# A change to a kernel

A Trainium2 kernel in raw Bass. Each change is traced through the code before it is run; then its result is given, and at the end why.

## The inputs

From the reference program:

~~~python
D_MODEL = 1024
BATCH = 1
SEQ = 512
DEPTH = 2
N_A_LAYERS = DEPTH // 2
N_B_LAYERS = DEPTH - N_A_LAYERS
D_FF = 4 * D_MODEL
NORM_EPS = 1e-6
NEG = -1e30
DIFF_HEAD_DIM = 64
DIFF_HEADS = D_MODEL // (2 * DIFF_HEAD_DIM)
Q_BLOCK = 128
REL_BUCKETS = 32
REL_MAX_DIST = 128
REL_HEADS = 2 * DIFF_HEADS
NSA_HEAD_DIM = 64
NSA_HEADS = D_MODEL // NSA_HEAD_DIM
NSA_KV_HEADS = 4
NSA_GROUP = NSA_HEADS // NSA_KV_HEADS
CMP_LEN = 32
CMP_STRIDE = 16
CMP_HIDDEN = 256
SLC_LEN = 64
SLC_TOPK = 16
SLC_FORCED_LOCAL = 2
FORCE_BONUS = 1e4
WINDOW = 512
NSA_Q_BLOCK = 32
NSA_IN_COLS = NSA_HEADS * NSA_HEAD_DIM + 3 * NSA_HEADS
KV_COLS = 6 * NSA_KV_HEADS * NSA_HEAD_DIM
DEPTH_2 = 1
D_MIX = D_MODEL
SSD_WIDTH = D_MIX // 2
SSD_HEAD_DIM = 64
SSD_HEADS = SSD_WIDTH // SSD_HEAD_DIM
SSD_GROUPS = 2
SSD_STATE = 128
SSD_CONV = 4
SSD_CHUNK = 128
ATTN_WIDTH = D_MIX // 4
ATTN_HEAD_DIM = 64
ATTN_HEADS = ATTN_WIDTH // ATTN_HEAD_DIM
ATTN_BLOCK = 128
CONV_KERNEL = 31
N_EXPERT_GROUPS = 4
def setup_inputs(seed=0):
    out = dict(first_inputs(seed))
    for name, value in second_inputs(seed + 1).items():
        if name != "x":
            out[name + "_2"] = value
    return out
def setup_inputs(seed=0):
    import zlib
    import numpy as np
    out = dict(_drawn_inputs(seed))
    spreads = {}
    factors = {'attn_norm': 4.241,
     'a_subln': 5.806,
     'kv_ada_b': 6.801,
     'kv_norm': 8.0,
     'cmp_pos': 4.323,
     'norm_mix_g_2': 5.763,
     'ssd_conv_b_2': 6.833,
     'ssd_d_2': 64.0,
     'ssd_norm_g_2': 8.0,
     'fox_f_bias_2': 48.872,
     'fox_norm_g_2': 8.0,
     'cm_conv_b_2': 8.0,
     'cm_ln_g_2': 8.0,
     'cm_ln_b_2': 8.0,
     'norm_ffn_g_2': 5.463,
     'b_router_group_2': 8.0,
     'b_router_expert_2': 8.0,
     'final_norm_g_2': 8.287}
    for name, (base, spread) in spreads.items():
        noise = np.random.default_rng([zlib.crc32(name.encode()), seed]).standard_normal(out[name].shape)
        drawn = base * np.exp(spread * noise) if base else spread * noise
        out[name] = __import__('jax').numpy.asarray(drawn.astype(out[name].dtype))
    for name, factor in factors.items():
        out[name] = (out[name] * factor).astype(out[name].dtype)
    return out
~~~

## The kernel

This version passes the check below. Parts that the changes do not touch are left out, as marked.

~~~python
import math
from contextlib import ExitStack
import numpy as np
import concourse.bass as bass
from concourse import mybir
F32 = mybir.dt.float32
I32 = mybir.dt.int32
U32 = mybir.dt.uint32
ACT = mybir.ActivationFunctionType
ALU = mybir.AluOpType
AX = mybir.AxisListType
P = 128
T = 512
NT = T // P
# ... lines 15 to 20 left out
HD = 64
SCALE = HD ** -0.5
# ... lines 23 to 25 left out
NSA_G, NSA_R = 4, 4
N_CMP = 31
SSD_HEADS = 8
EXPERTS, EGROUPS, EPG = 32, 4, 8
D_EXP = 512
OVER = 9
# ... lines 32 to 65 left out
CON = {}
def con_plan():
# ... lines 68 to 74 stand in the diff
N_CON = con_plan()
class Chain:
    def __init__(self, eng, sem, base=0):
        self.eng, self.sem, self.base, self.n = eng, sem, base, 0
    def link(self, ins):
        self.n += 1
        ins.then_inc(self.sem, 1)
        self.eng.wait_ge(self.sem, self.base + self.n)
    def round(self, it, per_round, start=0):
        self.base, self.n = start + it * per_round, 0
# ... lines 85 to 103 left out
def con(m, name, rows=P):
    at, n = CON[name]
    return m.con[0:rows, at:at + n]
# ... lines 107 to 144 left out
def phase_start(nc, m):
    at, n = STREAM["ada_a"]
    with Phase(nc) as ph:
        sem = ph.sem
        small, xin, sig, cs, chn, acc_ready, row_sum, mod_done, bias_mm, bias_sb, lamc, sqd, summed, rooted = (
            sem(s) for s in ("small", "xin", "sig", "cs", "chn", "acc_ready", "row_sum", "mod_done",
                             "bias_mm", "bias_sb", "lamc", "sqd", "summed", "rooted"))
        sg = m.big[:, 8192:8208]
        rb = m.big[0:16, 8256:8256 + 640]
        acc = m.big[:, 0:1024].rearrange("p (b n) -> p b n", b=2)
        lamt = m.big[:, 9000:9000 + 256]
        with nc.Block(no_gpsimd_drain=True) as block:
            @block.sync
            def _(sp):
                load_stream(m, sp, 0, 1)
                sp.dma_start(m.vec[:], m.d_vec).then_inc(small, 16)
                sp.dma_start(m.con[:], m.d_con).then_inc(small, 16)
                load_stream(m, sp, 1, RING)
                sp.dma_start(m.xT[:], m.d_x.rearrange("(k p) t -> p k t", p=P)).then_inc(xin, 16)
# ... lines 164 to 170 stand in the diff
                act.activation(sg, m.vec[:, 0:16], ACT.Exp, scale=-1.0).then_inc(sig, 1)
                act.wait_ge(lamc, 4)
# ... lines 173 to 177 left out
                act.activation(m.rs[:], m.ps[:, 2, :], ACT.Sqrt, bias=m.eps[:, 0:1], scale=1.0 / D).then_inc(rooted, 1)
            @block.vector
            def _(dve):
# ... lines 181 to 185 left out
                c1.link(dve.memset(rb[:, 512:640], NEG))
# ... lines 187 to 200 left out
                dve.tensor_copy(rb[:, 0:512], m.ps[0:16, 0, :]).then_inc(bias_sb, 3)
# ... lines 202 to 240 left out
    return dve.tensor_tensor(out.rearrange("p (i q) -> p i q", i=NT), con(m, "ident")[:, None, :].to_broadcast([P, NT, P]),
                             st[:, :, None].to_broadcast([P, NT, P]), ALU.mult)
# ... lines 243 to 251 left out
def square_rows(m, act, sq, scale, j, freed, sqd):
# ... lines 253 to 256 left out
    else:
        act.activation(sq.at(j), m.xT[:, j, :], ACT.Square, scale=scale[:, j:j + 1]).then_inc(sqd, 1)
# ... lines 259 to 273 left out
def phase_norm(nc, m, tag, outs):
    src, tiles = m.xT, KT
    with Phase(nc) as ph:
# ... lines 277 to 280 left out
        with nc.Block(no_gpsimd_drain=True) as block:
# ... lines 282 to 306 left out
            def _(dve):
                c1 = Chain(dve, chn)
                for j, (gain, scale, shift, out) in enumerate(outs):
                    g = m.gain[:, j * 8:j * 8 + tiles]
                    if scale is None:
                        c1.link(dve.tensor_copy(g, gain))
                    else:
                        c1.link(dve.scalar_tensor_tensor(g, scale, 1.0, gain, ALU.add, ALU.mult))
# ... lines 315 to 322 left out
                c1.link(dve.tensor_tensor(own, m.ps[:, 0, :].rearrange("p (i q) -> p i q", i=NT),
                                          con(m, "ident")[:, None, :].to_broadcast([P, NT, P]), ALU.mult))
                inverse_rms_rows(m, summed, KT // 2, dve, c1, m.st[:, 0:NT], own, D, var_in, rt)
                diagonal(m, dve, m.rs[:], m.st[:, 0:NT]).then_inc(spread, 1)
                dve.wait_ge(spread_ok, 1)
                for j, (gain, scale, shift, out) in enumerate(outs):
                    for k in range(tiles):
                        dve.scalar_tensor_tensor(out[:, k, :], src[:, k, :], m.gain[:, j * 8 + k:j * 8 + k + 1],
                                                 m.ps[:, 1, :], ALU.mult, ALU.mult).then_inc(scaled, 1)
def phase_diff(nc, m):
    at, _ = STREAM["diff"]
    b = m.big
    take = lambda o, n: b[:, o:o + n]
    qs = take(0, 1024).rearrange("p (s t) -> p s t", s=2)
# ... lines 337 to 339 left out
    ex = take(3584, 2560).rearrange("p (m n) -> p m n", m=2)
    aT = take(6144, 1280)
    rel = take(7424, 2048).rearrange("p (s m n) -> p s m n", s=2, m=2)
# ... lines 343 to 345 left out
    mx, sm, rc, ng = st[:, 0:8], st[:, 8:16], st[:, 16:24], st[:, 24:32]
    off = [0, 128, 384, 768]
    koff = [0, 512, 896, 1152]
    ident = con(m, "ident")
    with Phase(nc) as ph:
        sem = ph.sem
        (proj, q_sb, k_sb, v_sb, score, biased, negged, expd, recs, part1, comb, tr, tr_sb, vtr, v_tok, pv, o_sb,
         acc_ready, row_sum, mod_done, rel_in0, rel_in1, chn, hs, h_ok) = (
            sem(s) for s in ("proj", "q_sb", "k_sb", "v_sb", "score", "biased", "negged", "expd", "recs", "part1",
# ... lines 355 to 364 left out
        with nc.Block(no_gpsimd_drain=True) as block:
            @block.sync
            def _(sp):
                sp.wait_ge(m.rel_out, 16)
                def load_rel(h, s):
                    for mm in range(2):
                        sp.dma_start(rel[:, s, mm, :], m.rel_tab(2 * h + mm)).then_inc(rel_in[s], 16)
# ... lines 372 to 387 left out
            def _(pe):
# ... lines 389 to 400 left out
                def v_rows(h, s):
                    pe.wait_ge(v_sb, h + 1)
                    pe.wait_ge(q_sb, h + 1)
                    for i in range(NT):
                        last = pe.transpose(m.ps[:, 2, i * P:(i + 1) * P], vs[:, i * P:(i + 1) * P], ident)
                    last.then_inc(vtr, 1)
                def step(h, s, half, last_head):
                    pe.wait_ge(k_sb, h + 1)
                    for mm in range(2):
# ... lines 410 to 416 stand in the diff
                        project(h + 1, 1 - s, half + s)
                    pe.wait_ge(acc_ready, h + 1)
                    pe.wait_ge(mod_done, h + 1)
                    sum_rows(m, pe, acc[:, s, :], m.ps[:, 7, 0:4], 4).then_inc(row_sum, 1)
                    for kt in range(NT):
                        pe.wait_ge(comb, 4 * h + 4)
                        if kt >= 2:
# ... lines 424 to 430 stand in the diff
                    pe.wait_ge(tr_sb, 4 * h + 4)
                    pe.wait_ge(v_tok, h + 1)
# ... lines 433 to 453 left out
                both(pe, step)
            @block.scalar
            def _(act):
                def evac(h, s):
                    act.wait_ge(proj, 3 * h + 1)
                    act.activation(qs[:, s, :], m.ps[:, 2, :], ACT.Copy, scale=SCALE).then_inc(q_sb, 1)
                    act.wait_ge(proj, 3 * h + 3)
                    act.activation(vs, m.ps[:, 4, :], ACT.Copy).then_inc(v_sb, 1)
                def v_evac(h, s):
                    act.wait_ge(vtr, h + 1)
                    act.activation(vt[:, s, :], m.ps[:, 2, :], ACT.Copy).then_inc(v_tok, 1)
                def step(h, s, half, last_head):
                    for mm in range(2):
                        act.wait_ge(negged, 2 * h + mm + 1)
                        for i in range(NT):
                            e = ex[:, mm, off[i]:off[i] + (i + 1) * P]
                            act.activation(e, e, ACT.Exp, bias=ng[:, 4 * mm + i:4 * mm + i + 1],
                                           accum_out=sm[:, 4 * mm + i:4 * mm + i + 1]).then_inc(expd, 1)
                    if not last_head:
                        evac(h + 1, 1 - s)
                    for kt in (0, 1):
# ... lines 475 to 477 left out
                        act.activation(aT[:, koff[kt]:koff[kt] + T - kt * P], m.ps[:, 5 + kt % 2, 0:T - kt * P],
                                       ACT.Copy).then_inc(tr_sb, 1)
# ... lines 480 to 482 left out
                    act.activation(oT[:, bass.ds(h, 1), :].rearrange("p o t -> p (o t)"), m.ps[:, 3, :],
                                   ACT.Copy).then_inc(o_sb, 1)
# ... lines 485 to 489 left out
            def _(dve):
# ... lines 491 to 494 left out
                def step(h, s, half, last_head):
                    c1.round(h, 7)
                    dve.wait_ge(rel_in[s], 32 * (half + 1))
                    for mm in range(2):
                        for i in range(NT):
                            dve.wait_ge(score, 8 * h + 4 * mm + i + 1)
                            dve.sem_inc(m.turn, 1)
                            w = (i + 1) * P
                            dve.tensor_tensor_reduce(ex[:, mm, off[i]:off[i] + w], m.ps[:, i % 2, 0:w],
                                                     rel[:, s, mm, T - w:T], 1.0, -3.0e38, ALU.add, ALU.max,
                                                     mx[:, 4 * mm + i:4 * mm + i + 1]).then_inc(biased, 1)
                        dve.wait_ge(biased, 8 * h + 4 * mm + 4)
# ... lines 507 to 509 left out
                    dve.reciprocal(rc, sm).then_inc(recs, 1)
                    dve.wait_ge(recs, 2 * h + 1)
                    dve.tensor_scalar(rc[:, 4:8], rc[:, 4:8], m.lam[:, 3:4], None, ALU.mult).then_inc(recs, 1)
                    dve.wait_ge(recs, 2 * h + 2)
                    for i in range(NT):
# ... lines 515 to 517 left out
                        dve.scalar_tensor_tensor(e0, e1, rc[:, 4 + i:5 + i], e0, ALU.mult, ALU.add).then_inc(comb, 1)
# ... lines 519 to 528 left out
                    dve.tensor_tensor(m.mod0[:, bass.ds(16 + 4 * h, 4)], m.ps[:, 7, 0:4],
                                      fl(m, "ada_b0")[:, bass.ds(16 + 4 * h, 4)], ALU.add).then_inc(mod_done, 1)
# ... lines 531 to 537 left out
            def _(pool):
                def step(h, s, half, last_head):
                    pool.wait_ge(recs, 2 * h + 1)
                    for i in range(NT):
                        e0 = ex[:, 0, off[i]:off[i] + (i + 1) * P]
                        pool.tensor_tensor(e0, e0, rc[:, i:i + 1].to_broadcast([P, (i + 1) * P]), ALU.mult).then_inc(part1, 1)
                both(pool, step)
def phase_residual(nc, m, name, actT, gate, gains):
    at, n = STREAM[name]
    sq = Squares(m, 0)
    with Phase(nc) as ph:
        sem = ph.sem
        mm, added, sqd, freed, summed, rooted = (sem(x) for x in ("mm", "added", "sqd", "freed", "summed", "rooted"))
        with nc.Block(no_gpsimd_drain=True) as block:
# ... lines 552 to 555 left out
            def _(pe):
                for c in range(2):
# ... lines 558 to 560 left out
                    for j in range(4):
# ... lines 562 to 564 left out
                        last.then_inc(mm, 1)
                    pe.wait_ge(mm, 4 * c + 4)
# ... lines 567 to 573 left out
            def _(act):
# ... lines 575 to 578 left out
                act.activation(m.rs[:], m.ps[:, 0, :], ACT.Sqrt, bias=m.eps[:, 0:1], scale=1.0 / D).then_inc(rooted, 1)
            @block.vector
            def _(dve):
                for j, (gain, scale) in enumerate(gains):
                    dve.scalar_tensor_tensor(m.gain[:, 8 * j:8 * j + 8], scale, 1.0, gain, ALU.add, ALU.mult)
                for j in range(8):
                    if j >= 2:
                        add_squares(dve, sq, j - 1, sqd, freed)
                    dve.wait_ge(mm, j + 1)
# ... lines 588 to 591 left out
def phase_headnorm(nc, m):
    with Phase(nc) as ph:
        sem = ph.sem
        sq_even, sq_odd, summed, var_in, rooted, spread, spread_ok, chn, done = (sem(s) for s in (
# ... lines 596 to 598 left out
        with nc.Block(no_gpsimd_drain=True) as block:
# ... lines 600 to 614 left out
            def _(dve):
# ... lines 616 to 622 left out
                for h in range(8):
                    dve.wait_ge(spread_ok, h + 1)
                    dve.scalar_tensor_tensor(m.oT[:, h, :], m.oT[:, h, :], m.gain[:, 0:1], bank(h),
                                             ALU.mult, ALU.mult).then_inc(done, 1)
def phase_mlp(nc, m, name1, name2, shift, gate, cvec, mod_out, mod_bias, width, gains, inner=None):
# ... lines 628 to 631 left out
    def modulations(dve, c1, j, n, it, acc_ready, row_sum, mod_done):
# ... lines 633 to 638 left out
        dve.tensor_tensor(mod_out[:, bass.ds(tiles * j, tiles)], m.ps[:, 7, 0:tiles],
                          mod_bias[:, bass.ds(tiles * j, tiles)], ALU.add).then_inc(mod_done, 1)
# ... lines 641 to 644 left out
    with Phase(nc) as ph:
        sem = ph.sem
        mm, relu, sq, acc_ready, row_sum, mod_done, chn, zeroed, hs, h_ok = (sem(s) for s in (
            "mm", "relu", "sq", "acc_ready", "row_sum", "mod_done", "chn", "zeroed", "hs", "h_ok"))
        outs = [(shift, m.hT)]
        with nc.Block(no_gpsimd_drain=True) as block:
            @block.gpsimd
            def _(pool):
# ... lines 653 to 656 left out
                for d, b0, b1 in ((m.d_xs, 0, BLOCKS + OVER), (m.d_ys, BLOCKS, BLOCKS + OVER)):
                    for h in range(2):
                        pool.dma_start(d[b0 * P:b1 * P, h * T:(h + 1) * T].rearrange("(b p) n -> p b n", p=P),
                                       m.zero[:, None, :].to_broadcast([P, b1 - b0, T])).then_inc(m.zfill, 16)
# ... lines 661 to 664 left out
            def _(pe):
                pe.sem_inc(relu, 4)
                pe.sem_inc(mod_done, 1)
                with pe.Fori(0, 4) as it:
                    for c in range(2):
# ... lines 670 to 672 left out
                        for j in range(4):
# ... lines 674 to 679 left out
                            last.then_inc(mm, 1)
                        pe.wait_ge(mm, 8 * it + 4 * c + 4)
# ... lines 682 to 686 left out
            def _(act):
                act.sem_inc(sq, 2)
                shift_rows(act, outs, hs, h_ok)
                with act.Fori(0, 4) as it:
                    for c in range(8):
                        act.wait_ge(mm, 8 * it + c + 1)
# ... lines 693 to 708 left out
    with Phase(nc) as ph:
        sem = ph.sem
        mm, used, added, acc_ready, row_sum, mod_done, chn, sqd, freed, sqd2, freed2, summed, rooted = (
            sem(s) for s in ("mm", "used", "added", "acc_ready", "row_sum", "mod_done", "chn", "sqd", "freed", "sqd2",
                             "freed2", "summed", "rooted"))
        with nc.Block(no_gpsimd_drain=True) as block:
# ... lines 715 to 718 left out
            def _(pe):
                for half in range(2):
                    for c in range(4):
# ... lines 722 to 726 left out
                        for j in range(4):
# ... lines 728 to 732 left out
                            if c == 3:
                                last.then_inc(mm, 1)
# ... lines 735 to 741 left out
                        if c == 3:
                            pe.wait_ge(mm, 4 * half + 4)
# ... lines 744 to 764 left out
            def _(act):
# ... lines 766 to 772 left out
                act.activation(m.rs[:], m.ps[:, 1, :], ACT.Sqrt, bias=bias, scale=1.0 / D).then_inc(rooted, 1)
# ... lines 774 to 778 left out
            def _(dve):
                c1 = Chain(dve, chn)
                for half in range(2):
                    for c in range(4):
# ... lines 783 to 794 left out
                        if c == 3:
                            for j in range(4):
# ... lines 797 to 801 left out
                                dve.wait_ge(mm, f + 1)
# ... lines 803 to 816 left out
def phase_cmp(nc, m):
# ... lines 818 to 824 left out
    with Phase(nc) as ph:
        sem = ph.sem
        kv, split, posd, fc, zeroed, act1, kc, vc, gl, done, hs, h_ok = (sem(s) for s in (
# ... lines 828 to 836 left out
        with nc.Block(no_gpsimd_drain=True) as block:
# ... lines 838 to 845 left out
            def _(pe):
# ... lines 847 to 861 left out
                last.then_inc(gl, 1)
# ... lines 863 to 865 left out
                for s in range(2):
# ... lines 867 to 869 left out
                    for h in range(2):
                        for j in range(16):
                            pe.wait_ge(posd, 16 * s + j + 1)
                            last = pe.matmul(m.ps[:, 2 * s + h, 0:124], w[:, j, h * P:(h + 1) * P], rp[:, s, j, :, :],
                                             start=(j == 0), stop=(j == 15))
# ... lines 875 to 880 stand in the diff
                    last = pe.matmul(m.ps[:, 5, 0:P], w2k[:, h * P:(h + 1) * P], hid[:, 0, h, :, :],
                                     start=(h == 0), stop=(h == 1))
                last.then_inc(kc, 1)
                pe.wait_ge(act1, 5)
# ... lines 885 to 889 left out
            @block.scalar
            def _(act):
                shift_rows(act, outs, hs, h_ok)
                copies(act, lambda o, i: act.activation(o, i, ACT.Copy), 1)
                act.wait_ge(gl, 1)
                act.activation(m.gates, m.ps[:, 4, 0:192], ACT.Sigmoid).then_inc(act1, 1)
                act.wait_ge(zeroed, 2)
                for i in range(4):
                    act.wait_ge(fc, i + 1)
                    act.activation(hid[:, i // 2, i % 2, :, 0:N_CMP],
                                   m.ps[:, i, 0:124].rearrange("p (g n) -> p g n", g=NSA_G),
                                   ACT.Gelu_apprx_tanh).then_inc(act1, 1)
            @block.vector
            def _(dve):
# ... lines 904 to 906 left out
                pos = fl(m, "cmp_pos")
                for s in range(2):
# ... lines 909 to 914 stand in the diff
                dve.wait_ge(zeroed, 2)
                for r in range(NSA_R):
                    dve.tensor_copy(m.vbd.rearrange("p (g n) -> p g n", g=NSA_G)[32 * r:32 * r + 32, :, r * HD:(r + 1) * HD],
                                    m.ps[0:32, 6, 0:256].rearrange("p (g n) -> p g n", g=NSA_G)).then_inc(done, 1)
def phase_nsa(nc, m):
    at, _ = STREAM["nsa"]
    b = m.big
    take = lambda o, n: b[:, o:o + n]
    hkv = m.hkv
    qs = take(4096, 1024).rearrange("p (s t) -> p s t", s=2)
# ... lines 925 to 927 left out
    ex = take(7168, 2560).rearrange("p (s n) -> p s n", s=2)
    aT = take(9728, 2560).rearrange("p (s n) -> p s n", s=2)
    rel = take(12288, 2048).rearrange("p (r n) -> p r n", r=NSA_R)
    pcT = take(14336, 512)
    t = m.tmp
    cs = t[:, 0:512].rearrange("p (i r n) -> p i r n", i=NT, r=NSA_R)
    kcg, vbg = t[:, 512:544], t[:, 544:800]
    gg = t[:, 800:848].rearrange("p (i n) -> p i n", i=NT)
    mx = t[:, 848:856].rearrange("p (s i) -> p s i", s=2)
    ng = t[:, 856:864].rearrange("p (s i) -> p s i", s=2)
# ... lines 938 to 944 stand in the diff
    g4 = lambda a: a.rearrange("p (i r) -> p i r", i=NT)
    with Phase(nc) as ph:
        sem = ph.sem
        (proj, q_sb, k_sb, v_sb, score, biased, negged, expd, scaled, tr, tr_sb, vtr, v_tok, pv, omm, o_sb,
         kcg_in, cscore, cmax, cexp, cready, ctr, pct_sb, ggs, chn) = (
            sem(s) for s in ("proj", "q_sb", "k_sb", "v_sb", "score", "biased", "negged", "expd", "scaled", "tr",
# ... lines 951 to 957 left out
        with nc.Block(no_gpsimd_drain=True) as block:
            @block.sync
            def _(sp):
                for r in range(NSA_R):
                    sp.dma_start(rel[:, r, :], m.rel_tab(r)).then_inc(rel_in[r], 16)
                with sp.Fori(0, NSA_G - 1) as g:
# ... lines 964 to 969 left out
                    for r in range(NSA_R):
                        sp.wait_ge(biased, 32 * g + 8 * r + 8)
                        sp.dma_start(rel[:, r, :], m.rel_tab(4 * g + 4 + r)).then_inc(rel_in[r], 16)
                load_stream(m, sp, at + 4 * NSA_G, at + 4 * NSA_G + RING)
            @block.gpsimd
            def _(pool):
                def step(g, last):
                    pool.wait_ge(omm, 2 * g + 1)
                    pool.tensor_copy(kcg, m.kcT[:, bass.ds(32 * g, 32)]).then_inc(kcg_in, 1)
                    pool.tensor_copy(vbg, m.vbd[:, bass.ds(256 * g, 256)]).then_inc(kcg_in, 1)
# ... lines 980 to 982 left out
            def _(pe):
# ... lines 984 to 996 left out
                def v_rows(g):
                    pe.wait_ge(v_sb, 2 * g + 2)
                    for i in range(NT):
                        last = pe.transpose(m.ps[:, 4, i * P:(i + 1) * P], vT[:, i * P:(i + 1) * P], ident)
                    last.then_inc(vtr, 1)
                def cmp_scores(g):
                    pe.wait_ge(q_sb, 2 * g + 2)
                    pe.wait_ge(kcg_in, 2 * g + 2)
                    pe.wait_ge(pct_sb, g + 1)
                    for h in range(2):
                        for i in range(NT):
                            for r in (h, h + 2):
                                last = pe.matmul(m.ps[:, 7, (4 * i + r) * 32:(4 * i + r + 1) * 32],
                                                 qs[64 * h:64 * h + 64, r // 2, i * P:(i + 1) * P],
# ... lines 1011 to 1013 left out
                def scores(g, u):
                    r, br = u // 2, u % 2
                    h = 64 * (r % 2)
                    if u == 0:
                        pe.wait_ge(q_sb, 2 * g + 2)
                        pe.wait_ge(k_sb, 4 * g + 4)
                        pe.wait_ge(v_sb, 2 * g + 2)
# ... lines 1021 to 1027 stand in the diff
                    n = 32 * g + 4 * u
                    if u == 0:
                        pe.wait_ge(v_tok, g + 1)
                    pe.wait_ge(scaled, n + 4)
                    for kt in range(NT):
                        if kt >= 2:
# ... lines 1034 to 1040 stand in the diff
                        pe.wait_ge(o_sb, 2 * g + u // 4 + 1)
                    o = 64 * (r % 2)
                    for kt in range(NT):
                        last = pe.matmul(m.ps[o:o + 64, 6, kt * P:T], vt[:, kt, br * HD:(br + 1) * HD],
                                         aT[:, u % 2, koff[kt]:koff[kt] + T - kt * P],
                                         start=(br == 0 and kt == 0), stop=False, skip_group_check=True)
# ... lines 1047 to 1052 left out
                def step(g, last_group):
                    for u in range(8):
# ... lines 1055 to 1058 left out
                            project(g + 1, g + 1)
                        if u == 2:
                            pe.wait_ge(cready, g + 1)
                            for i in range(NT):
                                last = pe.transpose(m.ps[:, 7, i * P:(i + 1) * P],
                                                    cs[:, i, :, :].rearrange("p r n -> p (r n)"), ident)
                            last.then_inc(ctr, 1)
                        apply(g, u)
                    if not last_group:
                        v_rows(g + 1)
                        cmp_scores(g + 1)
# ... lines 1070 to 1078 left out
            @block.scalar
            def _(act):
                def evac(g):
                    for j in range(2):
                        act.wait_ge(proj, 4 * g + 1 + j)
                        act.activation(qs[:, j, :], m.ps[:, j, :], ACT.Copy, scale=SCALE).then_inc(q_sb, 1)
                    for j in range(2):
                        act.wait_ge(proj, 4 * g + 3 + j)
                        act.activation(vT[64 * j:64 * j + 64, :], m.ps[64:128, 2 + j, :], ACT.Copy).then_inc(v_sb, 1)
                def v_evac(g):
                    act.wait_ge(vtr, g + 1)
                    act.activation(vt[:, :, :], m.ps[:, 4, :].rearrange("p (k n) -> p k n", k=NT),
                                   ACT.Copy).then_inc(v_tok, 1)
                def exps(g, u):
                    act.wait_ge(negged, 8 * g + u + 1)
                    for i in range(NT):
                        e = ex[:, u % 2, off[i]:off[i] + (i + 1) * P]
                        act.activation(e, e, ACT.Exp, bias=ng[:, u % 2, i:i + 1],
                                       accum_out=sm[:, u % 2, i:i + 1]).then_inc(expd, 1)
                def step(g, last_group):
                    for u in range(8):
# ... lines 1100 to 1102 left out
                        if u == 3:
                            act.wait_ge(ctr, g + 1)
                            act.wait_ge(omm, 2 * g + 1)
                            act.activation(pcT, m.ps[:, 7, :], ACT.Copy).then_inc(pct_sb, 1)
                        for kt in (0, 1):
# ... lines 1108 to 1110 left out
                            act.activation(aT[:, u % 2, koff[kt]:koff[kt] + T - kt * P],
                                           m.ps[:, 4 + kt % 2, 0:T - kt * P], ACT.Copy).then_inc(tr_sb, 1)
# ... lines 1113 to 1118 left out
                        if u == 1:
                            act.wait_ge(cmax, g + 1)
                            act.activation(cs[:, :, :, :], cs[:, :, :, :], ACT.Exp).then_inc(cexp, 1)
                        if u % 4 == 3:
                            p2 = u // 4
                            act.wait_ge(omm, 2 * g + p2 + 2)
                            act.activation(m.oT[:, bass.ds(2 * g + p2, 1), :].rearrange("p o t -> p (o t)"),
                                           m.ps[:, 6, :], ACT.Copy).then_inc(o_sb, 1)
# ... lines 1127 to 1131 left out
            def _(dve):
# ... lines 1133 to 1137 left out
                def bias(g, u):
                    r, br = u // 2, u % 2
                    if br == 0:
                        dve.wait_ge(rel_in[r], 16 * g + 16)
                    for i in range(NT):
# ... lines 1143 to 1145 left out
                        dve.tensor_tensor_reduce(ex[:, u % 2, off[i]:off[i] + w], m.ps[:, i, 0:w],
                                                 rel[:, r, T - w:T], 1.0, -3.0e38, ALU.add, ALU.max,
                                                 mx[:, u % 2, i:i + 1]).then_inc(biased, 1)
# ... lines 1149 to 1162 stand in the diff
                        if u < 7:
                            bias(g, u + 1)
# ... lines 1165 to 1173 left out
                        if u == 0:
                            dve.wait_ge(cscore, 2 * g + 2)
                            neg = con(m, "cmp_neg").rearrange("p (i o n) -> p i o n", i=NT, o=1)
                            c1.link(dve.tensor_tensor(cs, m.ps[:, 7, :].rearrange("p (i r n) -> p i r n", i=NT, r=NSA_R),
                                                      neg.to_broadcast([P, NT, NSA_R, 32]), ALU.add))
                            c1.link(dve.tensor_reduce(g4(cm), cs, AX.X, ALU.max))
                            dve.tensor_tensor(cs, cs, g4(cm)[:, :, :, None].to_broadcast([P, NT, NSA_R, 32]),
                                              ALU.subtract).then_inc(cmax, 1)
                        if u == 1:
# ... lines 1183 to 1185 left out
                            ok = con(m, "cmp_ok").rearrange("p (i o n) -> p i o n", i=NT, o=1)
                            c1.link(dve.tensor_tensor(g4(cw), g4(cw), gg.rearrange("p i (r b) -> p i r b", b=3)[:, :, :, 0],
                                                      ALU.mult))
                            dve.tensor_tensor(cs, cs, ok.to_broadcast([P, NT, NSA_R, 32]), ALU.mult).then_inc(ggs, 1)
# ... lines 1190 to 1210 left out
def phase_mix_in(nc, m):
# ... lines 1212 to 1222 left out
    with Phase(nc) as ph:
# ... lines 1224 to 1230 left out
        with nc.Block(no_gpsimd_drain=True) as block:
# ... lines 1232 to 1276 left out
            def _(act):
                shift_rows(act, outs, hs, h_ok)
                for n in range(20):
# ... lines 1280 to 1283 left out
                    if n < 4:
                        act.activation(sg[:, n - 2, :], src, ACT.Sigmoid).then_inc(read_a, 1)
                    elif n < 12:
                        act.activation(raw[:, n - 4, 3:515], src, ACT.Copy).then_inc(read_a, 1)
                    elif n < 16:
                        act.activation(zs[:, n - 12, :], src, ACT.Silu).then_inc(read_a, 1)
                    else:
                        act.activation(q[:, n - 16, :], src, ACT.Copy, scale=SCALE).then_inc(read_a, 1)
# ... lines 1292 to 1296 left out
                act.activation(v[:, :, :], m.ps[:, 6:8, :].rearrange("p b (i n) -> p (b i) n", i=2),
                               ACT.Copy).then_inc(vread, 1)
# ... lines 1299 to 1340 left out
def phase_decay(nc, m):
# ... lines 1342 to 1346 left out
    with Phase(nc) as ph:
        sem = ph.sem
        ready, expd, chn, summed, ac = (sem(s) for s in ("ready", "expd", "chn", "summed", "ac"))
        with nc.Block(no_gpsimd_drain=True) as block:
# ... lines 1351 to 1359 left out
            def _(dve):
# ... lines 1361 to 1375 left out
                dve.tensor_tensor(m.da.rearrange("p (i h) -> p i h", i=NT), d[:, :, 0:8],
                                  an[:, None, :].to_broadcast([P, NT, 8]), ALU.mult).then_inc(ready, 1)
# ... lines 1378 to 1397 left out
def phase_ssd(nc, m):
# ... lines 1399 to 1411 left out
    ident = con(m, "ident")
    tri = con(m, "tri_ones")[:, 0:P]
    steps = [(c, g) for c in range(NT) for g in range(2)]
    with Phase(nc) as ph:
        sem = ph.sem
        xt, xd, bt, btc, pr, rb, er_ok, msk, dexp, cbt, cpr, mready, yd, st, stn, chn, zeroed, fin = (
# ... lines 1418 to 1542 left out
def phase_fox(nc, m):
# ... lines 1544 to 1548 left out
    ex = x[:, 0:2560].rearrange("p (s n) -> p s n", s=2)
# ... lines 1550 to 1555 left out
    ident = con(m, "ident")
# ... lines 1557 to 1559 left out
    off = [0, 128, 384, 768]
# ... lines 1561 to 1748 left out
def phase_route(nc, m):
# ... lines 1750 to 1756 left out
    gl, el = lg3[:, :, 0:EGROUPS], lg3[:, :, EGROUPS:36]
# ... lines 1758 to 1770 left out
    ident = con(m, "ident")
# ... lines 1772 to 1831 left out
                c1.link(dve.tensor_tensor(gq, gq, ibc(con(m, "prio4"), EGROUPS), ALU.mult))
# ... lines 1833 to 1846 left out
                    c1.link(dve.tensor_tensor(hot[j], hot[j], ibc(con(m, "prio32"), EXPERTS), ALU.mult))
# ... lines 1848 to 1861 left out
                c1.link(dve.scalar_tensor_tensor(key, cnt, float(EXPERTS), con(m, "tie"), ALU.mult, ALU.add))
# ... lines 1863 to 1873 left out
                dve.tensor_scalar(tmp32[0:EXPERTS, :], con(m, "lt32", EXPERTS), nbc[0:EXPERTS, 0:1], None, ALU.mult
                                  ).then_inc(base_in, 1)
# ... lines 1876 to 1895 left out
                c1.link(dve.tensor_tensor(cube, cube, con(m, "iota32")[:, None, :].to_broadcast([P, EXPERTS, EXPERTS]),
                                          ALU.mult))
                c1.link(dve.tensor_reduce(key, cube, AX.X, ALU.add))
                dve.tensor_copy(m.order[:], key).then_inc(ordered, 1)
                c1.link(dve.tensor_tensor(cmp, con(m, "blk")[:, :, None].to_broadcast([P, OVER, EXPERTS]),
                                          incl[:, None, :].to_broadcast([P, OVER, EXPERTS]), ALU.is_ge))
# ... lines 1902 to 1924 left out
def phase_experts(nc, m):
# ... lines 1926 to 1933 left out
    ident = con(m, "ident")
    block_rows = lambda d, t: d[PLACES[t] * P:(PLACES[t] + 1) * P, :]
    with Phase(nc) as ph:
# ... lines 1937 to 1943 left out
        with nc.Block(no_gpsimd_drain=True) as block:
# ... lines 1945 to 2004 left out
            def _(act):
# ... lines 2006 to 2013 left out
                for t in range(BLOCKS):
# ... lines 2015 to 2024 left out
                    act.activation(y[:, s, 0:512], m.ps[:, 6, :], ACT.Copy).then_inc(ya, 1)
# ... lines 2026 to 2051 left out
def phase_over_blocks(nc, m, first, count, xin, expert_of):
# ... lines 2053 to 2060 left out
    ident = con(m, "ident")
    with Phase(nc) as ph:
# ... lines 2063 to 2079 left out
        with nc.Block(no_gpsimd_drain=True) as block:
# ... lines 2081 to 2103 left out
            def _(pe):
                def front(n, s, r):
# ... lines 2106 to 2111 left out
                    for j, done in ((0, g_ok), (1, u_ok)):
# ... lines 2113 to 2116 left out
                        last.then_inc(done, 1)
# ... lines 2118 to 2138 left out
            def _(act):
                def x_half(n, s):
                    act.wait_ge(xtr, n + 1)
                    act.activation(xt[:, s, 0:512], m.ps[:, 0, :], ACT.Copy).then_inc(xa, 1)
# ... lines 2143 to 2145 left out
                def step(n, s, r, early):
# ... lines 2147 to 2149 left out
                    act.activation(ht[:, s, :], m.ps[:, 0, :], ACT.Copy).then_inc(ht_ok, 1)
# ... lines 2151 to 2155 left out
                    act.activation(y[:, s, 0:512], m.ps[:, 6, :], ACT.Copy).then_inc(ya, 1)
# ... lines 2157 to 2185 left out
def phase_overflow(nc, m):
    blocks = nc.values_load(m.bexp[0:1, OVER:OVER + 1], min_val=0, max_val=OVER)
# ... lines 2188 to 2190 left out
def phase_combine(nc, m):
    g_f = m.mod2[:, 40:48]
    buf = lambda i, j: m.ring[:, i, j * D:(j + 1) * D]
    ident = con(m, "ident")
    with Phase(nc) as ph:
        sem = ph.sem
        chn, summed, tr, added = (sem(x) for x in ("chn", "summed", "tr", "added"))
        with nc.Block(no_gpsimd_drain=True) as block:
            @block.gpsimd
            def _(pool):
                for i in range(NT):
                    for j in range(2):
                        c = 8 + 4 * j + i
                        pool.indirect_dma_start(buf(i, j), None, m.d_ys,
                                                bass.IndirectOffsetOnAxis(ap=m.idx[:, c:c + 1], axis=0)).then_inc(m.got[i], 16)
# ... lines 2206 to 2220 left out
            def _(pe):
                for i in range(NT):
                    pe.wait_ge(summed, i + 1)
                    for k in range(KT):
                        last = pe.transpose(m.ps[:, 2 * i + k // 4, (k % 4) * P:(k % 4 + 1) * P],
                                            buf(i, 0)[:, k * P:(k + 1) * P], ident)
# ... lines 2227 to 2235 left out
def build(nc, A, out=None, upto=99, debug=None):
    m = Mem()
    m.d_vec, m.d_con, m.d_x, m.d_nsa = A["vec"], A["con"], A["x"], A["nsa"]
    m.d_gate, m.d_up, m.d_down = A["gate"], A["up"], A["down"]
# ... lines 2240 to 2248 stand in the diff
        m.xT = sb("xT", [P, KT, T])
        m.hT = sb("hT", [P, KT, T])
        m.ring = sb("ring", [P, RING, CH])
        m.big = sb("big", [P, 16384])
        m.tmp = sb("tmp", [P, 2048])
        m.rs = sb("rs", [P, T])
        m.vec = sb("vec", [P, N_VEC])
        m.con = sb("con", [P, N_CON])
# ... lines 2257 to 2259 left out
        m.rs_in = m.tmp[:, 1536:2048]
# ... lines 2261 to 2268 left out
        m.rel_out = ctx.enter_context(nc.semaphore("rel_out"))
        m.wfull = [ctx.enter_context(nc.semaphore(f"wfull{j}")) for j in range(WBUF)]
        m.xin = [ctx.enter_context(nc.semaphore(f"xover{j}")) for j in range(2)]
# ... lines 2272 to 2275 left out
        m.hkv = m.big[:, 0:4096].rearrange("p (k t) -> p k t", k=KT)
# ... lines 2277 to 2280 left out
        m.bexp = sb("bexp", [P, OVER + 1], I32)
        m.wts = sb("wts", [P, 2, NT])
        m.st = sb("st", [P, 32])
        m.dtf, m.da, m.acs, m.cdec, m.dend, m.ftok = (small[:, a:b] for a, b in (
            (0, 48), (48, 80), (80, 112), (112, 144), (144, 176), (176, 192)))
# ... lines 2286 to 2291 stand in the diff
        steps = [
            lambda: phase_start(nc, m),
# ... lines 2294 to 2337 left out
def arrays_of(I):
# ... lines 2339 to 2407 left out
    def cput(name, a):
        at, n = CON[name]
        a = np.asarray(a, np.float32)
        assert a.shape[1] == n, (name, a.shape)
# ... lines 2412 to 2417 stand in the diff
    cput("tri_strict", q > r)
    dist = (T - 1 - np.arange(T)).astype(np.float32)
# ... lines 2420 to 2422 left out
                    * np.float32(BUCKETS - half)).astype(np.int32)
    bucket = np.where(dist < half, dist, np.minimum(large, BUCKETS - 1)).astype(int)
    cput("bucket", np.arange(BUCKETS)[:, None] == bucket[None, :])
    ok = np.zeros((P, NT, 32), bool)
    for i in range(NT):
        ok[:, i, :N_CMP] = (np.arange(N_CMP) * 16 + 31)[None, :] <= (i * P + np.arange(P))[:, None]
    cput("cmp_ok", ok.reshape(P, 128)); cput("cmp_neg", np.where(ok, 0, NEG).reshape(P, 128))
    cput("prio4", np.broadcast_to(4 - np.arange(4), (P, 4)))
    cput("prio32", np.broadcast_to(8 - np.arange(32) % 8, (P, 32)))
    cput("lt32", np.arange(32)[:, None] < np.arange(32)[None, :])
    cput("blk", np.broadcast_to(np.arange(OVER), (P, OVER)))
    tie = EXPERTS - 1.0 - np.arange(EXPERTS)
    tie[:PINNED] += (PINNED - np.arange(PINNED)) * float(1 << 17)
    cput("tie", np.broadcast_to(tie, (P, EXPERTS)))
    cput("iota32", np.broadcast_to(np.arange(EXPERTS), (P, EXPERTS)))
    out["con"] = cn
    return out
def kernel(**inputs):
# ... lines 2441 to 2444 left out
    A = {name[3:]: nc.dram_tensor(name, a.shape, mybir.dt.from_np(a.dtype), kind="ExternalInput").ap()
         for name, a in arrays.items()}
    out = nc.dram_tensor("out", (D, T), F32, kind="ExternalOutput").ap()
# ... lines 2448 to 2450 left out
~~~

## The check

Each version is built for the chip and then run in the instruction-level simulator with its race detector on. The run must end, and the outputs must be finite and agree with the reference within bounds. A version can fail by a data race, a semaphore race, a deadlock, NaN or inf, wrong values, a read of memory that it has not written, or a refusal by the build. The simulator fills memory that was never written with NaN and refuses most reads of bytes that still belong to an earlier tile. The race detector takes semaphore waits and drains, with what follows from them, as order. Queue order serves between TensorE's matmuls and transposes, except in the row-tile case below; on another engine it does not order a compute instruction's write after an earlier compute instruction's read, whatever the distance. It also counts as data races, when nothing orders them, two engines on one PSUM bank and 32-partition quadrant, reads included; two matmuls from different row tiles of one tiling mode into one bank and quadrant; and two Pool instructions in which different Q7 cores both read or both write the same 16 partitions, the cores being counted from each operand's start partition. A wait on an engine's compute instruction covers its earlier compute instructions. Most reads of SBUF or PSUM bytes last written under another tensor's name are refused, padding included.

## Change 1, to the kernel above

~~~diff
--- before.py
+++ after.py
@@ -68,7 +68,7 @@
     at = 0
     for name, n in (("ident", 128), ("tri_ones", 512), ("neg_upper_t", 128), ("neg_future", 128),
                     ("bucket", 512), ("cmp_neg", 128), ("cmp_ok", 128), ("tri_strict", 128),
-                    ("prio4", 4), ("prio32", 32), ("lt32", 32), ("blk", OVER), ("tie", 32), ("iota32", 32)):
+                    ("prio4", 4), ("prio32", 32), ("lt32", 32), ("blk", OVER), ("tie", 32), ("iota32", 32), ("flip", 128)):
         CON[name] = (at, n)
         at += n
     return at
@@ -164,7 +164,7 @@
                 prefetch(m, sp, "ada_a")
                 sp.wait_ge(xin, 16)
                 sp.wait_ge(bias_sb, 3)
-                sp.dma_start(m.d_rel, rb[:, None, :].to_broadcast([16, P, 640])).then_inc(m.rel_out, 16)
+                sp.dma_start(m.d_rel, rb).then_inc(m.rel_out, 16)
             @block.scalar
             def _(act):
                 act.wait_ge(small, 32)
@@ -410,7 +410,7 @@
                         for i in range(NT):
                             if mm or i >= 2:
                                 pe.wait_ge(biased, 8 * h + 4 * mm + i - 1)
-                            pe.matmul(m.ps[:, i % 2, 0:(i + 1) * P], qs[64 * mm:64 * mm + 64, s, i * P:(i + 1) * P],
+                            pe.matmul(m.ps[:, i % 2, 0:(i + 1) * P], qs[64 * mm:64 * mm + 64, s, i * P:(i + 1) * P][:, ::-1],
                                       ks[64 * mm:64 * mm + 64, s, 0:(i + 1) * P], start=True, stop=True
                                       ).then_inc(score, 1)
                     if not last_head:
@@ -424,7 +424,7 @@
                             pe.wait_ge(tr_sb, 4 * h + kt - 1)
                         for i in range(kt, NT):
                             last = pe.transpose(m.ps[:, 5 + kt % 2, (i - kt) * P:(i - kt + 1) * P],
-                                                ex[:, 0, off[i] + kt * P:off[i] + (kt + 1) * P], ident)
+                                                ex[:, 0, off[i] + kt * P:off[i] + (kt + 1) * P], con(m, "flip"))
                         last.then_inc(tr, 1)
                     if not last_head:
                         v_rows(h + 1, 1 - s)
@@ -875,6 +875,8 @@
                         last.then_inc(fc, 1)
                     pe.wait_ge(fc, 2 * s + 2)
                     pe.sem_inc(m.free[(at + 1 + s) % RING], 1)
+                pe.wait_ge(act1, 1)
+                pe.matmul(m.ps[:, 7, 0:192], con(m, "flip"), m.gates, start=True, stop=True).then_inc(gl, 1)
                 pe.wait_ge(act1, 3)
                 w2k, w2v = fl(m, "cmp_w2k"), fl(m, "cmp_w2v")
                 for h in range(2):
@@ -909,6 +911,8 @@
                     for j in range(16):
                         dve.tensor_scalar(rp[:, s, j, :, :], kvc[:, s, :, 2 * j:2 * j + 481:16],
                                           pos[:, 16 * s + j:16 * s + j + 1], None, ALU.add).then_inc(posd, 1)
+                dve.wait_ge(gl, 2)
+                dve.tensor_copy(m.gates_flip, m.ps[:, 7, 0:192]).then_inc(done, 1)
                 dve.wait_ge(kc, 1)
                 dve.tensor_copy(m.kcT, m.ps[:, 5, 0:P]).then_inc(done, 1)
                 dve.wait_ge(vc, 1)
@@ -938,7 +942,9 @@
     sm = t[:, 864:872].rearrange("p (s i) -> p s i", s=2)
     rc = t[:, 872:880].rearrange("p (s i) -> p s i", s=2)
     cm, cw = t[:, 880:896], t[:, 896:912]
+    gf = t[:, 912:960].rearrange("p (i n) -> p i n", i=NT)
     gates = m.gates.rearrange("p (i n) -> p i n", i=NT)
+    gates_flip = m.gates_flip.rearrange("p (i n) -> p i n", i=NT)
     ident = con(m, "ident")
     off = [0, 128, 384, 768]
     koff = [0, 512, 896, 1152]
@@ -1021,7 +1027,7 @@
                     for i in range(NT):
                         if u > 0:
                             pe.wait_ge(biased, 32 * g + 4 * (u - 1) + i + 1)
-                        pe.matmul(m.ps[:, i, 0:(i + 1) * P], qs[h:h + 64, r // 2, i * P:(i + 1) * P],
+                        pe.matmul(m.ps[:, i, 0:(i + 1) * P], qs[h:h + 64, r // 2, i * P:(i + 1) * P][:, ::-1],
                                   kb[h:h + 64, br, 0:(i + 1) * P], start=True, stop=True).then_inc(score, 1)
                 def apply(g, u):
                     r, br = u // 2, u % 2
@@ -1034,7 +1040,7 @@
                             pe.wait_ge(tr_sb, n + kt - 1)
                         for i in range(kt, NT):
                             last = pe.transpose(m.ps[:, 4 + kt % 2, (i - kt) * P:(i - kt + 1) * P],
-                                                ex[:, u % 2, off[i] + kt * P:off[i] + (kt + 1) * P], ident)
+                                                ex[:, u % 2, off[i] + kt * P:off[i] + (kt + 1) * P], con(m, "flip"))
                         last.then_inc(tr, 1)
                     pe.wait_ge(tr_sb, n + 4)
                     if u % 4 == 0:
@@ -1149,14 +1155,15 @@
                     dve.wait_ge(biased, 32 * g + 4 * u + 4)
                     dve.tensor_scalar(ng[:, u % 2, :], mx[:, u % 2, :], -1.0, None, ALU.mult).then_inc(negged, 1)
                 def step(g, last_group):
-                    c1.round(g, 22, 1)
+                    c1.round(g, 23, 1)
                     c1.link(dve.tensor_copy(gg, gates[:, :, bass.ds(12 * g, 12)]))
+                    c1.link(dve.tensor_copy(gf, gates_flip[:, :, bass.ds(12 * g, 12)]))
                     for u in range(8):
                         n = 32 * g + 4 * u
                         r, br = u // 2, u % 2
                         dve.wait_ge(expd, n + 4)
                         c1.link(dve.reciprocal(rc[:, u % 2, :], sm[:, u % 2, :]))
-                        c1.link(dve.tensor_tensor(rc[:, u % 2, :], rc[:, u % 2, :], gg[:, :, 3 * r + 1 + br], ALU.mult))
+                        c1.link(dve.tensor_tensor(rc[:, u % 2, :], rc[:, u % 2, :], gf[:, :, 3 * r + 1 + br], ALU.mult))
                         for i in range(NT):
                             e = ex[:, u % 2, off[i]:off[i] + (i + 1) * P]
                             dve.tensor_scalar(e, e, rc[:, u % 2, i:i + 1], None, ALU.mult).then_inc(scaled, 1)
@@ -2240,9 +2247,9 @@
     m.d_xs = nc.dram_tensor("slot_rows", (SLOTS, D), F32).ap()
     m.d_ys = nc.dram_tensor("expert_rows", (SLOTS, D), F32).ap()
     m.stream = A["stream"]
-    rel = nc.dram_tensor("rel_scratch", (16, P, 640), F32).ap()
+    rel = nc.dram_tensor("rel_scratch", (16, 640), F32).ap()
     m.d_rel = rel
-    skew = bass.AP(tensor=rel.tensor, offset=127, ap=[[P * 640, 16], [639, P], [1, T]])
+    skew = bass.AP(tensor=rel.tensor, offset=0, ap=[[640, 16], [1, P], [1, T]])
     m.rel_tab = lambda i: skew[bass.ds(i, 1), :, :].rearrange("o p j -> p (o j)")
     with ExitStack() as ctx:
         sb = lambda name, shape, dt=F32: ctx.enter_context(nc.sbuf_tensor(name, shape, dt))
@@ -2286,6 +2293,7 @@
         m.vbd = m.big[:, 14848 + 128:16384 - 384]
         m.kcT = m.big[:, 14848:14848 + 128]
         m.gates = m.big[:, 16384 - 384:16384 - 192]
+        m.gates_flip = m.big[:, 16384 - 192:16384]
         m.ps = ctx.enter_context(nc.psum_tensor("ps", [P, 8, 512], F32))
         m.full = [ctx.enter_context(nc.semaphore(f"full{i}")) for i in range(RING)]
         m.free = [ctx.enter_context(nc.semaphore(f"free{i}")) for i in range(RING)]
@@ -2412,6 +2420,7 @@
         cn[:a.shape[0], at:at + n] = a
     r, q = np.arange(P)[:, None], np.arange(P)[None, :]
     cput("ident", np.eye(P))
+    cput("flip", np.eye(P)[::-1])
     cput("tri_ones", np.arange(T)[None, :] >= r)
     cput("neg_upper_t", np.where(q >= r, 0, NEG))
     cput("neg_future", np.where(q <= r, 0, NEG))
~~~

### Trace

1. The hunks in order.
- `con_plan`: "flip" of 128 columns is appended to `m.con`.
- `phase_start`: the DMA to `m.d_rel` is now `rb` [16, 640] with no broadcast.
- `phase_diff` scores: the stationary operand `qs` is taken with `[:, ::-1]`, banks 0 and 1.
- `phase_diff` transposes: `ident` becomes `con(m, "flip")`, banks 5 and 6.
- `phase_cmp` PE: a wait on `act1`, then a matmul of flip and `m.gates` into bank 7, incrementing `gl`.
- `phase_cmp` DVE: waits `gl` 2, copies bank 7 to `m.gates_flip`, increments `done`.
- `phase_nsa`: new views `gf` (tmp 912:960) and `gates_flip`; reversed `qs`, banks 0 to 3; flip transposes, banks 4 and 5; `c1.round` 22 to 23, one more link, and `gf` in place of `gg` in the `rc` product.
- `build`: `rel_scratch` is (16, 640), skew offset 0 and steps 640, 1, 1; `m.gates_flip` is big 16192:16384.
- `arrays_of`: flip is the row-reversed identity.

2. The constant. The name is appended last, so all earlier offsets stay. `N_CON = con_plan()` sizes `m.con`, and `cput` asserts width 128, which `np.eye(P)[::-1]` has. All 128 rows are filled. `m.con` grows by 512 bytes per partition. RING and CH are not printed, so no total can be formed. The load in `phase_start` covers the whole of `m.con`.

3. Relative table: do the new rows match reversed queries? Old: offset 127 + 639p + j = 640p + (127 - p + j), so row p reads rb[127 - p + j]. New: row p reads rb[p + j], which is the old row 127 - p. Bounds: head 15, p = 127, j = 511 gives 9600 + 638 = 10238, below 10240. The mask: for block i and w = 128(i+1), true query 127 - p and key k use index p + 384 - 128i + k = 511 - dist. A negative dist gives 512 or more, where `memset(rb[:, 512:640], NEG)` holds. The largest index is 638, inside the row. The overlap is only in a DMA source, which the Trainium skill's DMA page permits to repeat elements. The closing lines are the new `skew` and the memset.

4. Order of the table. The write waits `bias_sb` 3 as before, source and destination are both [16, 640] float32, and completion raises `rel_out` to 16. `phase_diff` waits `m.rel_out` 16 before `load_rel`. The DVE producer of columns 512:640 is linked before the `bias_sb` increment. No read precedes the full count. `rel_tab` keeps the shape [P, 512] for both phases: `bass.ds(i, 1)` steps 640 and the trailing pair gives p and j. NSA heads reach 4·2 + 4 + 3 = 11 + 4 = 15 in the loop for g = 2.

5. That last sum needs correcting: 4·2 + 4 + 3 is already 15, which is the last head and in range.

6. Reversed stationary operand. `qs[64*mm:64*mm+64, s, i*P:(i+1)*P][:, ::-1]` is 64 partitions by 128 columns with step -1, starting at the last column. Dim 0 still steps one row. Output row p is then query 127 - p of block i, matching step 3. Is a backward column step legal for weights? The Trainium skill's TensorE page gives -1,023 to 1,024 as the step range for the fast load of non-fp32 weights, and states no ban on negative steps for the rest. These operands are F32. The bytes read are those of the old operand, so the `q_sb` waits cover them and the write-after-read on `qs` is unchanged.

7. Row statistics in `phase_diff`. Row p of `mx`, `ng`, `sm` and `rc` all come from the same row p of `ex`, hence from query 127 - p. Pool multiplies `e0` by `rc[:, i:i+1]`, DVE combines `e1` and `e0` in the same partition, and `m.lam` scales the `rc` columns. `m.lam` is printed only as column 3; its rows are built in left-out lines, where a value common to all queries is the natural content for a lambda. Nothing printed mixes flipped and plain rows before the transpose.

8. Does the flip undo the reversal? The TensorE page gives a transpose as `in.T @ identity`. With flip[p, j] = 1 at p = 127 - j, out[k, j] = ex[127 - j, k], so column j is query j. Masked entries are finite zeros after Exp. `aT` thus has the old contents, and `v_rows` keeps `ident`, right because values are never reversed. In transpose mode the page names the second operand as identity; whether a permutation is honoured rests on that product formula. Read as a product it gives the correct result; this stays the residual doubt. The flip transposes are fp32, so the pairing rule for 1- and 2-byte elements does not bear on them.

9. `phase_cmp` PE. The gate product goes to bank 4 and raises `gl` to 1. ACT waits `gl` 1, writes `m.gates` and raises `act1` to 1. PE, after both fc rounds, waits `act1` 1. Could this cycle? ACT reaches the sigmoid after its copies, needing nothing PE issues after fc. DVE finishes all 32 `posd` increments before its new wait on `gl` 2. PE waits fc 4, then `act1` 1, then issues. No cycle. The later waits `act1` 3 and 5 keep their counts, as PE adds nothing to `act1`.

10. Could `gl` reach a wait by two increments? Wait 1 can only be met by the first, because the second is issued after `act1` 1, which follows that wait. Wait 2 needs both, both on PE. Bank 7: printed uses are banks 0 to 3 for fc, 4 for gates, 5 for `kc` and 6 for values. An early use by the left-out kv part would be a PE write evacuated through `split`; posd rests on those splits, and fc rests on posd. The copy by DVE is behind `gl` 2, and no printed PE write to bank 7 follows. `start=True` clears bank 7's bits only, and 192 columns fit the bank. The operands are 128 partitions by 128 and 128 by 192, all in SBUF and F32.

11. `m.gates_flip[m, n]` = gates[127 - m, n]. It sits at big 16192:16384, straight after gates at 16000:16192, and ends at big's width. In NSA the printed takes end at 14848, then `kcT`, `vbd` to 16000, gates, then this. Does anything overwrite it? Lines 925 to 927 fall within the 5120 to 7168 gap. No printed buffer of either phase touches 16192 or above. The `done` increment raises its total from 5 to 6; no printed line waits on `done`, and any consumer sits in left-out lines.

12. NSA chain. Old links: 1 for `gg`, 16 for `rc`, 2 in u = 0, and 1 printed in u = 1, total 20. The left-out lines 1183 to 1185 must hold the other 2 for the constant 22. The new link makes 23. With start 1: g = 0 waits 2 to 24, g = 1 starts at base 24, g = 3 at base 70. `round(g, 23, 1)` agrees.

13. `gf` at tmp 912:960 begins where `cw` ends and stops before `rs_in` at 1536. It is 48 wide, shaped [P, 4, 12], like `gg`. Its last read in a group is the `rc` product at u = 7, which is linked, so the next write is ordered after it. The write is linked before the first `rc` read. `gf[:, :, 3*r+1+br]` reaches index 3·3 + 1 + 1 = 11, in range.

14. Which users need plain rows? `cmp_scores` keeps the unreversed `qs`, `cs` uses `cmp_neg`, `cmp_ok` and `gg`, and its transpose keeps `ident`; all consistent. The `ex` path uses reversed scores, reversed rel, `gf` and flip. The gate of query 127 - p meets row p. Each path is closed in itself.

15. No fault follows from the printed lines. The riskiest new access is the bank 7 matmul with its copy to `m.gates_flip`, closed by `dve.wait_ge(gl, 2)` and PE's `wait_ge(act1, 1)`. The remaining doubts are flip as a transpose operand, the negative stationary step, and left-out users of bank 7 or tmp 912:960. The forecast is that it passes.

Verdict before the run: it passes the check (chance of passing: 82 in 100).

### Result

The version was refused by the build.

~~~text
AssertionError: matmul: the stationary operand (lhsT) lowers to [[16384, 64], [-1, 128]], whose free dimension has a negative step; the compiler back end reads the stationary operand back to front, so lhsT cannot be reversed (the compiler back end: "RHS AP cannot have negative stride")
  line 387, in phase_diff: @block.tensor
  line 454, in _: both(pe, step)
  line 362, in both: step(2 * i + s, s, i, False)
  line 413, in step: pe.matmul(m.ps[:, i % 2, 0:(i + 1) * P], qs[64 * mm:64 * mm + 64, s, i * P:(i + 1) * P][:, ::-1],
~~~

## Trying a fix

The build refuses the score matmul of `phase_diff` at line 413: its stationary operand lowers to `[[16384, 64], [-1, 128]]`, 64 partitions and 128 columns with step -1. The added `[:, ::-1]` on `qs` makes that step; step 6 of the trace took it for legal. `scores` in `phase_nsa` holds the same slip, not reached yet. The row order must come from `qs` stored reversed within each block of 128 queries, which the ACT copy out of PSUM can supply without another buffer. In `phase_nsa`, `cmp_scores` reads the same `qs`, so its rows turn too: row p becomes query 127 - p. `cmp_neg` and `cmp_ok` must then be built for 127 - p, the `cw` product must take `gf`, and the `cs` transpose must take flip.

~~~diff
--- before.py
+++ after.py
@@ -411,5 +411,5 @@
                             if mm or i >= 2:
                                 pe.wait_ge(biased, 8 * h + 4 * mm + i - 1)
-                            pe.matmul(m.ps[:, i % 2, 0:(i + 1) * P], qs[64 * mm:64 * mm + 64, s, i * P:(i + 1) * P][:, ::-1],
+                            pe.matmul(m.ps[:, i % 2, 0:(i + 1) * P], qs[64 * mm:64 * mm + 64, s, i * P:(i + 1) * P],
                                       ks[64 * mm:64 * mm + 64, s, 0:(i + 1) * P], start=True, stop=True
                                       ).then_inc(score, 1)
@@ -457,5 +457,7 @@
                 def evac(h, s):
                     act.wait_ge(proj, 3 * h + 1)
-                    act.activation(qs[:, s, :], m.ps[:, 2, :], ACT.Copy, scale=SCALE).then_inc(q_sb, 1)
+                    act.activation(qs[:, s, :].rearrange("p (i q) -> p i q", i=NT),
+                                   m.ps[:, 2, :].rearrange("p (i q) -> p i q", i=NT)[:, :, ::-1],
+                                   ACT.Copy, scale=SCALE).then_inc(q_sb, 1)
                     act.wait_ge(proj, 3 * h + 3)
                     act.activation(vs, m.ps[:, 4, :], ACT.Copy).then_inc(v_sb, 1)
@@ -1028,5 +1030,5 @@
                         if u > 0:
                             pe.wait_ge(biased, 32 * g + 4 * (u - 1) + i + 1)
-                        pe.matmul(m.ps[:, i, 0:(i + 1) * P], qs[h:h + 64, r // 2, i * P:(i + 1) * P][:, ::-1],
+                        pe.matmul(m.ps[:, i, 0:(i + 1) * P], qs[h:h + 64, r // 2, i * P:(i + 1) * P],
                                   kb[h:h + 64, br, 0:(i + 1) * P], start=True, stop=True).then_inc(score, 1)
                 def apply(g, u):
@@ -1068,5 +1070,5 @@
                             for i in range(NT):
                                 last = pe.transpose(m.ps[:, 7, i * P:(i + 1) * P],
-                                                    cs[:, i, :, :].rearrange("p r n -> p (r n)"), ident)
+                                                    cs[:, i, :, :].rearrange("p r n -> p (r n)"), con(m, "flip"))
                             last.then_inc(ctr, 1)
                         apply(g, u)
@@ -1088,5 +1090,7 @@
                     for j in range(2):
                         act.wait_ge(proj, 4 * g + 1 + j)
-                        act.activation(qs[:, j, :], m.ps[:, j, :], ACT.Copy, scale=SCALE).then_inc(q_sb, 1)
+                        act.activation(qs[:, j, :].rearrange("p (i q) -> p i q", i=NT),
+                                       m.ps[:, j, :].rearrange("p (i q) -> p i q", i=NT)[:, :, ::-1],
+                                       ACT.Copy, scale=SCALE).then_inc(q_sb, 1)
                     for j in range(2):
                         act.wait_ge(proj, 4 * g + 3 + j)
@@ -1192,5 +1196,5 @@
                             c1.link(dve.reciprocal(cw, cw))
                             ok = con(m, "cmp_ok").rearrange("p (i o n) -> p i o n", i=NT, o=1)
-                            c1.link(dve.tensor_tensor(g4(cw), g4(cw), gg.rearrange("p i (r b) -> p i r b", b=3)[:, :, :, 0],
+                            c1.link(dve.tensor_tensor(g4(cw), g4(cw), gf.rearrange("p i (r b) -> p i r b", b=3)[:, :, :, 0],
                                                       ALU.mult))
                             dve.tensor_tensor(cs, cs, ok.to_broadcast([P, NT, NSA_R, 32]), ALU.mult).then_inc(ggs, 1)
@@ -2435,5 +2439,5 @@
     ok = np.zeros((P, NT, 32), bool)
     for i in range(NT):
-        ok[:, i, :N_CMP] = (np.arange(N_CMP) * 16 + 31)[None, :] <= (i * P + np.arange(P))[:, None]
+        ok[:, i, :N_CMP] = (np.arange(N_CMP) * 16 + 31)[None, :] <= (i * P + P - 1 - np.arange(P))[:, None]
     cput("cmp_ok", ok.reshape(P, 128)); cput("cmp_neg", np.where(ok, 0, NEG).reshape(P, 128))
     cput("prio4", np.broadcast_to(4 - np.arange(4), (P, 4)))
~~~

Both score matmuls read `qs` forward again, and the stored order still gives row p the query 127 - p. Semaphore counts, chain lengths and space stay as they were. The new risks are a backward PSUM read on ACT and left-out lines of `phase_nsa` that may use plain-row `gg` or `cs`. A second fault may have been hidden: flip as the second operand of a transpose, now also used for `cs`. These leave a fair but not certain chance. Chance of passing: 72 in 100.

The patched version passed the check.

The pass confirms forward stationary slices with `qs` stored reversed by the ACT copy; the patched version was not run on a chip. The patch cures the fault and adds no waits. It gives up the plain rows of the compressed branch. The hunks for `cmp_ok`, `cw` and `cs` were not tested alone. The copy to `gg` has no printed reader left and could go, with `c1.round` back at 22, if no left-out line reads `gg`.

## Why change 1 failed

The rule that decides comes from the message: lhsT may not have a negative free step. Before the change both score matmuls sliced `qs` forwards, so the rule was never touched. The Trainium skill's TensorE page gives column steps from -1,023 as a condition of fast weight load, for non-fp32 weights; for these F32 operands that row settles nothing.

On a chip. The build refuses this version, so no program exists and nothing reaches a chip.

The trace in hindsight. Step 6 reached the right line and asked the right question: "Is a backward column step legal for weights?" It then closed on a range given for fast weight load of non-fp32 operands, while itself noting "These operands are F32", and on its own reading that there was "no ban on negative steps for the rest". Neither settles legality for this operand. Step 15 named "the negative stationary step" as a remaining doubt but ranked it below the bank 7 copy. Of its two other doubts, flip as a transpose operand and left-out users of bank 7 or tmp 912:960, neither made the patched version fail. Its opening, "No fault follows from the printed lines", was false, because the reversed slice was printed.

Step 5 was wrong to say that the sum in step 4 needs correcting: "4·2 + 4 + 3 = 11 + 4 = 15" is true, since every side is 15. Its own value, the last head, is right. The table arithmetic of step 3 recounts correctly: 9600 + 638 = 10238, below 10240. Step 14 closed the compressed branch on an unreversed `qs`; once the reversal moves into the stored `qs`, that branch has to turn with it, because `cmp_scores` reads the same buffer.

To carry over. When a change reverses a matmul operand, check which of the two it is: a negative free step on the stationary operand is refused. Whether a step range given for fast weight load of other dtypes applies must be checked before it is used to pass an F32 lhsT. If the reversal moves into the stored operand, follow every other reader of that buffer.
